# A change to a kernel

A Trainium2 kernel in Tile. Each change is traced through the code before it is run; then its result is given, and at the end why.

## The reference

~~~python
import math
import jax, jax.numpy as jnp
from jax import lax
import numpy as np
D_MODEL = 1024
BATCH = 1
SEQ = 1024
DEPTH = 1
CHUNK = 64
Q_BLOCK = 128
GLA_HEADS = 4
GLA_DK = 128
GLA_DV = 256
GLA_LOWRANK = 16
GLA_GATE_TEMP = 16.0
MLA_HEADS = 8
MLA_Q_LORA = 384
MLA_KV_LORA = 256
MLA_NOPE = 128
MLA_ROPE = 64
MLA_V = 128
ROPE_THETA = 10000.0
D_FF = ((8 * D_MODEL // 3 + 255) // 256) * 256
NORM_EPS = 1e-6
IN_SPLITS = (
    GLA_HEADS * GLA_DK,
    GLA_HEADS * GLA_DK,
    GLA_HEADS * GLA_DV,
    GLA_HEADS * GLA_DV,
    GLA_LOWRANK,
    MLA_Q_LORA,
    MLA_KV_LORA,
    MLA_ROPE,
)
D_IN = sum(IN_SPLITS)
GLA_WIDTH = GLA_HEADS * GLA_DV
MLA_WIDTH = MLA_HEADS * MLA_V
kernel_name = "hybrid_gla_mla_gated_sandwich_block"
def rms_norm(x, g):
    xf = x.astype(jnp.float32)
    y = xf * lax.rsqrt(jnp.mean(xf * xf, axis=-1, keepdims=True) + NORM_EPS)
    return (y * g.astype(jnp.float32)).astype(x.dtype)
def rope_tables(positions):
    inv_freq = 1.0 / (ROPE_THETA ** (jnp.arange(0, MLA_ROPE, 2, dtype=jnp.float32) / MLA_ROPE))
    ang = positions.astype(jnp.float32)[..., None] * inv_freq
    return jnp.cos(ang), jnp.sin(ang)
def apply_rope(x, cos, sin):
    half = x.shape[-1] // 2
    x1 = x[..., :half].astype(jnp.float32)
    x2 = x[..., half:].astype(jnp.float32)
    out = jnp.concatenate([x1 * cos - x2 * sin, x2 * cos + x1 * sin], axis=-1)
    return out.astype(x.dtype)
def gla_branch(h_q, h_k, h_v, h_g, h_a, w_a2, b_a2, gla_norm):
    B, S, _ = h_q.shape
    n_chunks = S // CHUNK
    f32 = jnp.float32
    q = h_q.reshape(B, S, GLA_HEADS, GLA_DK).astype(f32) * (GLA_DK ** -0.5)
    k = h_k.reshape(B, S, GLA_HEADS, GLA_DK).astype(f32)
    v = h_v.reshape(B, S, GLA_HEADS, GLA_DV).astype(f32)
    log_a = jax.nn.log_sigmoid((h_a @ w_a2 + b_a2).astype(f32)) / GLA_GATE_TEMP
    log_a = log_a.reshape(B, S, GLA_HEADS, GLA_DK)
    def to_chunks(t):
        return t.reshape(B, n_chunks, CHUNK, GLA_HEADS, t.shape[-1]).transpose(1, 0, 3, 2, 4)
    q, k, v, log_a = to_chunks(q), to_chunks(k), to_chunks(v), to_chunks(log_a)
    b = jnp.cumsum(log_a, axis=3)
    b_end = b[:, :, :, -1:, :]
    k_dec = k * jnp.exp(b_end - b)
    chunk_decay = jnp.exp(b_end[:, :, :, 0, :])
    def step(state, inp):
        qc, kc, vc, dc = inp
        state = dc[..., None] * state + jnp.einsum('bhck,bhcv->bhkv', kc, vc)
        out = jnp.einsum('bhck,bhkv->bhcv', qc, state)
        return state, out
    state0 = jnp.zeros((B, GLA_HEADS, GLA_DK, GLA_DV), f32)
    _, o = lax.scan(step, state0, (q, k_dec, v, chunk_decay))
    o = o.transpose(1, 0, 3, 2, 4).reshape(B, S, GLA_HEADS, GLA_DV)
    o = rms_norm(o, gla_norm)
    g = h_g.reshape(B, S, GLA_HEADS, GLA_DV).astype(f32)
    o = o * jax.nn.silu(g)
    return o.reshape(B, S, GLA_WIDTH).astype(h_q.dtype)
def mla_branch(c_q, c_kv, k_pe, cos, sin, q_norm, w_uq, kv_norm, w_ukv):
    B, S, _ = c_q.shape
    q = (rms_norm(c_q, q_norm) @ w_uq).reshape(B, S, MLA_HEADS, MLA_NOPE + MLA_ROPE)
    q_nope = q[..., :MLA_NOPE]
    q_pe = apply_rope(q[..., MLA_NOPE:], cos[:, :, None, :], sin[:, :, None, :])
    kv = (rms_norm(c_kv, kv_norm) @ w_ukv).reshape(B, S, MLA_HEADS, MLA_NOPE + MLA_V)
    k_nope = kv[..., :MLA_NOPE]
    v = kv[..., MLA_NOPE:]
    k_pe = apply_rope(k_pe, cos, sin)
    scale = (MLA_NOPE + MLA_ROPE) ** -0.5
    n_blocks = S // Q_BLOCK
    def blocks(t):
        return t.reshape(B, n_blocks, Q_BLOCK, MLA_HEADS, t.shape[-1]).transpose(1, 0, 2, 3, 4)
    key_chunk = jnp.arange(S) // CHUNK
    def attend(args):
        qn_b, qp_b, blk = args
        s = (jnp.einsum('bqhd,bkhd->bhqk', qn_b, k_nope)
             + jnp.einsum('bqhr,bkr->bhqk', qp_b, k_pe)).astype(jnp.float32) * scale
        q_chunk = (blk * Q_BLOCK + jnp.arange(Q_BLOCK)) // CHUNK
        mask = key_chunk[None, :] <= q_chunk[:, None]
        s = jnp.where(mask[None, None], s, -jnp.inf)
        p = jax.nn.softmax(s, axis=-1).astype(v.dtype)
        return jnp.einsum('bhqk,bkhd->bqhd', p, v)
    o = lax.map(attend, (blocks(q_nope), blocks(q_pe), jnp.arange(n_blocks)))
    return o.transpose(1, 0, 2, 3, 4).reshape(B, S, MLA_WIDTH)
def setup_inputs(seed: int = 0) -> dict:
    key = jax.random.key(seed)
    ks = jax.random.split(key, 24)
    f32 = jnp.float32
    def w(k, shape, fan_in):
        return jax.random.normal(k, shape, f32) * (fan_in ** -0.5)
    def gain(k, dim):
        return 1.0 + 0.02 * jax.random.normal(k, (DEPTH, dim), f32)
    x = jax.random.normal(ks[0], (BATCH, SEQ, D_MODEL), f32)
    offsets = jax.random.randint(ks[1], (BATCH, 1), 0, 4096, dtype=jnp.int32)
    positions = offsets + jnp.arange(SEQ, dtype=jnp.int32)[None, :]
    return {
        "x": x,
        "positions": positions,
        "pre_mix_norm": gain(ks[2], D_MODEL),
        "w_in": w(ks[3], (DEPTH, D_MODEL, D_IN), D_MODEL),
        "w_a2": w(ks[4], (DEPTH, GLA_LOWRANK, GLA_HEADS * GLA_DK), GLA_LOWRANK),
        "b_a2": 0.1 * jax.random.normal(ks[5], (DEPTH, GLA_HEADS * GLA_DK), f32),
        "gla_norm": gain(ks[6], GLA_DV),
        "w_o_gla": w(ks[7], (DEPTH, GLA_WIDTH, D_MODEL), GLA_WIDTH),
        "q_norm": gain(ks[8], MLA_Q_LORA),
        "w_uq": w(ks[9], (DEPTH, MLA_Q_LORA, MLA_HEADS * (MLA_NOPE + MLA_ROPE)), MLA_Q_LORA),
        "kv_norm": gain(ks[10], MLA_KV_LORA),
        "w_ukv": w(ks[11], (DEPTH, MLA_KV_LORA, MLA_HEADS * (MLA_NOPE + MLA_V)), MLA_KV_LORA),
        "w_o_mla": w(ks[12], (DEPTH, MLA_WIDTH, D_MODEL), MLA_WIDTH),
        "w_gate": w(ks[13], (DEPTH, D_MODEL, 2 * D_MODEL), D_MODEL),
        "b_gate": 0.02 * jax.random.normal(ks[14], (DEPTH, 2 * D_MODEL), f32),
        "w_out": w(ks[15], (DEPTH, D_MODEL, D_MODEL), D_MODEL),
        "post_mix_norm": gain(ks[16], D_MODEL),
        "pre_ffn_norm": gain(ks[17], D_MODEL),
        "w_ffn_gate": w(ks[18], (DEPTH, D_MODEL, D_FF), D_MODEL),
        "w_ffn_up": w(ks[19], (DEPTH, D_MODEL, D_FF), D_MODEL),
        "w_ffn_down": w(ks[20], (DEPTH, D_FF, D_MODEL), D_FF),
        "post_ffn_norm": gain(ks[21], D_MODEL),
    }
def reference(x, positions, pre_mix_norm, w_in, w_a2, b_a2, gla_norm, w_o_gla,
              q_norm, w_uq, kv_norm, w_ukv, w_o_mla, w_gate, b_gate, w_out,
              post_mix_norm, pre_ffn_norm, w_ffn_gate, w_ffn_up, w_ffn_down,
              post_ffn_norm):
    cos, sin = rope_tables(positions)
    split_points = list(np.cumsum(IN_SPLITS)[:-1])
    for l in range(DEPTH):
        h = rms_norm(x, pre_mix_norm[l])
        proj = h @ w_in[l]
        h_q, h_k, h_v, h_g, h_a, c_q, c_kv, k_pe = jnp.split(proj, split_points, axis=-1)
        y_a = gla_branch(h_q, h_k, h_v, h_g, h_a, w_a2[l], b_a2[l], gla_norm[l]) @ w_o_gla[l]
        y_b = mla_branch(c_q, c_kv, k_pe, cos, sin, q_norm[l], w_uq[l], kv_norm[l], w_ukv[l]) @ w_o_mla[l]
        gates = jax.nn.sigmoid(h @ w_gate[l] + b_gate[l])
        g_a, g_b = jnp.split(gates, 2, axis=-1)
        mixed = (g_a * y_a + g_b * y_b) @ w_out[l]
        x = x + rms_norm(mixed, post_mix_norm[l])
        h = rms_norm(x, pre_ffn_norm[l])
        f = (jax.nn.silu(h @ w_ffn_gate[l]) * (h @ w_ffn_up[l])) @ w_ffn_down[l]
        x = x + rms_norm(f, post_ffn_norm[l])
    return x
_drawn_inputs = setup_inputs
def setup_inputs(seed=0):
    import zlib
    import numpy as np
    out = dict(_drawn_inputs(seed))
    spreads = {}
    factors = {'gla_norm': 27.216,
     'q_norm': 8.0,
     'kv_norm': 8.0,
     'b_gate': 8.0,
     'post_mix_norm': 3.474,
     'pre_ffn_norm': 3.449,
     'post_ffn_norm': 16.398,
     'b_a2': 3.849}
    for name, (base, spread) in spreads.items():
        noise = np.random.default_rng([zlib.crc32(name.encode()), seed]).standard_normal(out[name].shape)
        drawn = base * np.exp(spread * noise) if base else spread * noise
        out[name] = __import__('jax').numpy.asarray(drawn.astype(out[name].dtype))
    for name, factor in factors.items():
        out[name] = (out[name] * factor).astype(out[name].dtype)
    return out
~~~

## The kernel

This version passes the check below. Parts that the changes do not touch are left out, as marked.

~~~python
import math
from contextlib import ExitStack
import concourse.bass as bass
import concourse.tile as tile
from concourse import mybir
F32 = mybir.dt.float32
F32R = mybir.dt.float32r
I32 = mybir.dt.int32
AF = mybir.ActivationFunctionType
ALU = mybir.AluOpType
AX = mybir.AxisListType
PSUM = bass.MemoryType.PSUM
DRAM = bass.MemoryType.DRAM
P = 128
D = 1024
KD = D // P
S = 1024
NT = S // P
H2 = 512
HEADS_A = 4
DV = 256
HEADS_B = 8
CQ = 3
CKV = 2
NOPE = 128
ROPE = 64
DFF = 2816
KF = DFF // P
KH = KF // 2
EPS = 1e-6
MASKED = -3.0e38
INV_FREQ_BITS = [
# ... lines 33 to 37 left out
G_PRE, G_PM, G_PF, G_PO, G_Q, G_KV, G_GLA, G_BG, G_INV, G_ONE = 0, 8, 16, 24, 32, 35, 37, 39, 55, 56
G_N = 57
C_ID, C_ONES, C_REV, C_CH = 0, 128, 256, 384
C_N = 414
NU = 34
NH = 13
NRAW = 7
NW = 7
NPRE = 16
HPRE = 14
def body(tc, a, out):
    nc = tc.nc
    act, dve, pe, pool, dma = nc.scalar, nc.vector, nc.tensor, nc.gpsimd, nc.sync.dma_start
    ctx = ExitStack()
    cp = ctx.enter_context(tc.tile_pool(name="cp", bufs=1))
    sp = ctx.enter_context(tc.tile_pool(name="sp", bufs=1))
    pp = ctx.enter_context(tc.tile_pool(name="pp", bufs=1, space=PSUM))
    dp = ctx.enter_context(tc.tile_pool(name="dp", bufs=1, space=DRAM))
    cnt = [0]
    def nm(s):
        cnt[0] += 1
        return f"{s}_{cnt[0]}"
    def U(shape, dt=F32, name="u"):
        return sp.tile(shape, dt, tag="u", name=nm(name), bufs=NU)
    def Hf(name="h", dt=F32, shape=(P, H2)):
        return sp.tile(list(shape), dt, tag="h", name=nm(name), bufs=NH)
    def A(shape=(P, 2, H2), name="pA"):
        return pp.tile(list(shape), F32, tag="A", name=nm(name), bufs=2)
    def B(shape=(P, H2), name="pB"):
        return pp.tile(list(shape), F32, tag="B", name=nm(name), bufs=4)
    def A1(name):
        return A(name=name)[:, 0]
    def tiny(n, name="ty"):
        return sp.tile([P, n], F32, tag="tiny", name=nm(name), bufs=16)
    def mm(o, l, r, start, stop, skip=False):
        pe.matmul(o, l, r, start=start, stop=stop, skip_group_check=skip)
    def mm3(o, l, r, first, last, skip=False):
        mm(o, l[0], r[0], first, False, skip)
        mm(o, l[0], r[1], False, False, skip)
        mm(o, l[1], r[0], False, last, skip)
    def split(src, h, l):
        act.copy(h, src)
        dve.tensor_tensor(l, src, h.bitcast(F32), op=ALU.subtract)
    def wraw(src):
        n = src.shape[-1]
        raw = sp.tile([P, H2], F32, tag="raw", name=nm("raw"), bufs=NRAW)[:, :n]
        dma(raw, src)
        return raw
    def wop(src):
        n = src.shape[-1]
        h = sp.tile([P, H2], F32R, tag="wh", name=nm("wh"), bufs=NW)[:, :n]
        l = sp.tile([P, H2], F32R, tag="wl", name=nm("wl"), bufs=NW)[:, :n]
        split(src, h, l)
        return h, l
    def wload(src, n=P):
        res = []
        w = src.shape[-1]
        for c in range(0, w, H2):
            e = min(w, c + H2)
            h, l = wop(wraw(src[:, c:e]))
            for k in range((e - c) // n):
                res.append((h[:, k * n:(k + 1) * n], l[:, k * n:(k + 1) * n]))
        return res
    def cols(t, sl):
        return t[0][:, sl], t[1][:, sl]
    def proj(o, w, acts, sl):
        for kt, t in enumerate(acts):
            mm3(o, w[kt], cols(t, sl), kt == 0, kt == len(acts) - 1)
    HS = [slice(0, 512), slice(512, 1024)]
    ALL = slice(0, H2)
    def run(gen, n=1):
        if gen is not None:
            for _ in range(n):
                if next(gen, None) is None:
                    return
    def finish(gen):
        for _ in gen:
            pass
    bg = []
    def back(n=1):
        while bg and n > 0:
            if next(bg[0], None) is None:
                bg.pop(0)
            else:
                n -= 1
    cst = cp.tile([P, C_N], F32, name="cst")
    gn = cp.tile([P, G_N], F32, name="gn")
    tc.keep_in_program_order(act.preload_act_table_set("trig_and_small"))
    ident = cst[:, C_ID:C_ID + P]
    ones = cst[:, C_ONES:C_ONES + P]
    mhalf = cp.tile([P, 1], F32, name="mhalf")
    pool.memset(mhalf, -0.5)
    def g(c):
        return gn[:, c:c + 1]
    def rpow(dst, src, n):
        pool.tensor_tensor(dst, src, mhalf.broadcast_to([P, n]), op=ALU.pow)
    def norm(sq, dim, box, want_tok=None, ps=B):
        pst = ps(name="p_nrm1")
        sqs = sq if isinstance(sq, list) else [sq]
        for j in range(4):
            for i, s in enumerate(sqs):
                mm(pst[:, 2 * j:2 * j + 2], s[:, j * P:(j + 1) * P], ones[:, 0:2], i == 0, i == len(sqs) - 1)
        v = tiny(4)
        dve.tensor_scalar(v, pst[:, 0:8:2], 1.0 / dim, EPS, op0=ALU.mult, op1=ALU.add)
        r = tiny(4) if want_tok is None else want_tok
        rpow(r, v, 4)
        yield 1
        yield 1
        pb = ps(name="p_nrm2")
        for j in range(4):
            mm(pb[:, j * P:(j + 1) * P], r[:, j:j + 1].broadcast_to([P, P]), ident, True, True)
        rb = Hf("rb")
        act.copy(rb, pb)
        box.append(rb)
    csD = dp.tile([2, 32, 1024], F32, name="csD")
    cnD = dp.tile([5, P, 1024], F32, name="cnD")
    kpD = dp.tile([2, P, 1024], F32, name="kpD")
    crD = dp.tile([5, 2, P, H2], F32, name="crD")
    krD = dp.tile([64, 1024], F32, name="krD")
    oD = dp.tile([8, P, 1024], F32, name="oD")
    ogD = dp.tile([8, P, 1024], F32, name="ogD")
    gaD = dp.tile([8, P, 1024], F32, name="gaD")
    maD = dp.tile([8, P, H2], F32, name="maD")
    mgD = dp.tile([2, 8, P, H2], F32, name="mgD")
    gbD = dp.tile([8, P, 1024], F32, name="gbD")
    omD = dp.tile([8, P, 1024], F32, name="omD")
    x1D = dp.tile([2, 8, P, H2], F32, name="x1D")
    p1D = dp.tile([2, 16, P, H2], F32, name="p1D")
    hnD = dp.tile([8, P, 1024], F32, name="hnD")
    fD = dp.tile([7, KH, P, H2], F32, name="fD")
    sD = dp.tile([4, 4, P, KH * P], F32, name="sD")
    def rotary():
        R = lambda: Hf("rr", F32, (P, 256))
        pos = Hf("pos", I32, (P, 256))
        dma(pos, a["pos"])
        MAGIC = 1.5 * 2 ** 23
        TWO_PI = 2 * math.pi
        PI1 = math.floor(TWO_PI * 2 ** 12) / 2 ** 12
        PI2 = math.floor((TWO_PI - PI1) * 2 ** 28) / 2 ** 28
        PI3 = TWO_PI - PI1 - PI2
        def rnd(src, scale):
            t, o = R(), R()
            dve.tensor_scalar(t, src, scale, MAGIC, op0=ALU.mult, op1=ALU.add)
            dve.tensor_scalar(o, t, MAGIC, None, op0=ALU.subtract)
            return o
        def fma(n, c, add):
            o = R()
            dve.scalar_tensor_tensor(o, n, c, add, op0=ALU.mult, op1=ALU.add)
            return o
        def turns(m, step):
            c = (step / TWO_PI) % 1.0
            c = c - round(c)
            ch = round(c * 2 ** 12) / 2 ** 12
            f = R()
            dve.tensor_scalar(f, m, ch, None, op0=ALU.mult)
            r = rnd(f, 1.0)
            o = R()
            dve.tensor_tensor(o, f, r, op=ALU.subtract)
            return fma(m, c - ch, o)
        def wrap(v):
            n = rnd(v, 1.0 / TWO_PI)
            v = fma(n, -PI1, v)
            v = fma(n, -PI2, v)
            return fma(n, -PI3, v)
# ... lines 202 to 235 left out
    sq = U([P, 1024], name="sq")
# ... lines 237 to 246 left out
        for i, sl in enumerate(pieces):
# ... lines 248 to 265 left out
    rtok = cp.tile([P, NT], F32, name="rtok")
# ... lines 267 to 281 left out
        elif kt in (1, 3):
# ... lines 283 to 312 left out
    rev = cp.tile([P, P + 30], F32R, name="rev")
    act.copy(rev, cst[:, C_REV:C_REV + P + 30])
    dec = cp.tile([P, HEADS_A, 2 * NT], F32, name="dec")
# ... lines 316 to 353 left out
    def op4(srcs, name):
        res = []
        for s in srcs:
            hl = U([P, 2, H2], F32R, name)
            split(s, hl[:, 0], hl[:, 1])
            res.append((hl[:, 0], hl[:, 1]))
        return res
    def bprod(o, w, bop, first=True):
        h, l = w
        for k in range(4):
            ksl = slice(k * P, (k + 1) * P)
            mm3(o, (h[:, ksl], l[:, ksl]), bop[k], first and k == 0, k == 3, not first)
    def wino(ops, slot, groups, npre):
        kept = {}
        def prep(gi):
            wn, m0, m1, use = groups[gi]
            r = [[wraw(a[wn][m][:, i * H2:(i + 1) * H2]) for i in range(2)] for m in (m0, m1)]
# ... lines 371 to 384 left out
        def flush(depth):
            while len(pend) > depth:
                w, f = pend.pop(0)
                f(w)
        def task0(src, f):
            pend.append((wop(src), f))
            flush(2)
        def early1(gi):
            wn, m0, m1, use = groups[gi]
            r = [wraw(a[wn][m0][:, i * H2:(i + 1) * H2]) for i in range(2)]
# ... lines 395 to 397 left out
            def f1(w):
                st["x"] = B(name="p_pre")
                bprod(st["x"], w, ops["b11"])
                p1 = Hf("p1")
                act.copy(p1, st["x"])
                dma(p1D[slot, gi], p1)
            def f2(w):
                bprod(st["x"], w, ops["b21"], False)
                use(0, st["x"])
            task0(r[0], f1)
# ... lines 408 to 410 left out
        def full(gi, d, nxt, side):
            use = groups[gi][3]
            st = {}
            def banks():
                if gi % 2:
                    st["y"], st["z"], st["w"], st["x"] = [B(name="p_wb") for _ in range(4)]
                else:
                    q1, q2 = A(name="p_wa"), A(name="p_wa")
                    st["y"], st["z"], st["w"], st["x"] = q1[:, 0], q1[:, 1], q2[:, 0], q2[:, 1]
            def f1(w):
                banks()
                bprod(st["x"], w, ops["b11"])
                st["p1"] = Hf("p1")
                act.copy(st["p1"], st["x"])
            def f6(w):
                if gi < npre:
                    banks()
                    st["p1"] = kept.pop(gi)
                st["u2"], st["u3"] = Hf("u2"), Hf("u3")
                bprod(st["y"], w, ops["t2"])
                dve.tensor_tensor(st["u2"], st["y"], st["p1"], op=ALU.add)
            def f2(w):
                bprod(st["x"], w, ops["b21"], False)
                use(0, st["x"])
            def f7(w):
                bprod(st["y"], w, ops["t3"], False)
                dve.tensor_tensor(st["u3"], st["y"], st["p1"], op=ALU.add)
                if gi < npre:
                    c22()
            def f5(w):
                bprod(st["z"], w, ops["t1"])
                if gi >= npre:
                    c22()
            def c22():
                c = Hf("c22")
                dve.tensor_tensor(c, st["z"], st["u3"], op=ALU.add)
                use(3, c)
            def f4(w):
                bprod(st["w"], w, ops["t4"])
                dve.tensor_tensor(st["u3"], st["w"], st["u3"], op=ALU.add)
                use(2, st["u3"])
            def f3(w):
                bprod(st["z"], w, ops["b22"], False)
                dve.tensor_tensor(st["u2"], st["z"], st["u2"], op=ALU.add)
                use(1, st["u2"])
            res = None
            def task(src, f):
                task0(src, f)
                if gi % 2 == 0:
                    side(gi)
            if gi >= npre:
                task(d["a11"], f1)
            task(d["s2"], f6)
            if gi >= npre:
                task(d["a12"], f2)
            for n, f in ((("s3", f7), ("s1", f5)) if gi >= npre else (("s1", f5), ("s3", f7))):
                task(d[n], f)
            if nxt is not None:
                res = prep(nxt)
            task(d["a22"], f4)
            task(d["s4"], f3)
            return res
        def early():
            for gi in range(npre):
                yield from early1(gi)
            flush(0)
        def rest(side=lambda gi: None):
            d = prep(0)
            for gi in range(len(groups)):
                d = full(gi, d, gi + 1 if gi + 1 < len(groups) else None, side)
            flush(0)
        return early(), rest, lambda: flush(0)
    def t_ops(ops, b11, b12, b21, b22):
        t3 = Hf("t3")
        dve.tensor_tensor(t3, b22, b12, op=ALU.subtract)
        if len(ops["b22"]) < 4:
            ops["b22"] += op4([b22], "b22")
        yield 1
        dve.tensor_tensor(b12, b12, b11, op=ALU.subtract)
        dve.tensor_tensor(b22, b22, b12, op=ALU.subtract)
        ops["t2"] += op4([b22], "t2")
        ops["t3"] += op4([t3], "t3")
        ops["t1"] += op4([b12], "t1")
        dve.tensor_tensor(b21, b21, b22, op=ALU.subtract)
        ops["t4"] += op4([b21], "t4")
        yield 1
    def spilled_ops(ops, src):
        for p in range(4):
            blk = []
            for q, j in ((p, 0), (p, 1), (p + 4, 0), (p + 4, 1)):
                t = Hf("hb")
                dma(t, src[q][:, HS[j]])
                blk.append(t)
            yield 1
            yield from t_ops(ops, *blk)
    def load4(src):
        t = Hf("ld")
        dma(t, src)
        return op4([t], "ld")[0]
    def down_sums():
        for p in range(4):
            for c in range(0, KH * P, H2):
                e = min(KH * P, c + H2)
                a11, a12, a21, a22 = [wraw(a["wfd"][2 * p + i][:, k * KH * P + c:k * KH * P + e]) for i in range(2) for k in range(2)]
                yield 1
                dve.tensor_tensor(a22, a21, a22, op=ALU.add)
                dve.tensor_tensor(a21, a11, a21, op=ALU.subtract)
                dve.tensor_tensor(a11, a22, a11, op=ALU.subtract)
                dve.tensor_tensor(a12, a12, a11, op=ALU.subtract)
                for i, t in enumerate((a22, a11, a21, a12)):
                    dma(sD[i, p][:, c:e], t)
                yield 1
    def latent_norm(i):
        m0, n, gcol = ((0, CQ, G_Q), (CQ, CKV, G_KV))[i]
        for j in range(2):
            ts = []
            for m in range(m0, m0 + n):
                t = Hf("cl")
                dma(t, crD[m, j])
                ts.append(t)
            yield 1
            for k, t in enumerate(ts):
                act.activation(t, t, AF.Square)
                if k:
                    dve.tensor_tensor(ts[0], ts[0], t, op=ALU.add)
            yield 1
            box = []
            yield from norm(ts[0], n * P, box)
            ts = []
            for m in range(m0, m0 + n):
                t = Hf("cl")
                dma(t, crD[m, j])
                ts.append(t)
            yield 1
            for k, t in enumerate(ts):
                dve.scalar_tensor_tensor(t, t, g(gcol + k), box[0], op0=ALU.mult, op1=ALU.mult)
                dma(cnD[m0 + k][:, HS[j]], t)
            yield 1
# ... lines 549 to 560 left out
    def rot_tables():
        c = U([P, 1024], name="cos")
        s = U([P, 1024], name="sin")
        for q in range(4):
            dma(c[32 * q:32 * q + 32], csD[0])
            dma(s[32 * q:32 * q + 32], csD[1])
        act.mul(s[0:64], s[0:64], -1.0)
        return c, s
# ... lines 569 to 601 left out
    QS = P ** -0.5
    def gla_scan(hd, vh):
# ... lines 604 to 606 left out
        def kvp(t):
# ... lines 608 to 621 left out
            return sh, sl
        def out(t, sh, sl):
            if t % 2 == 0:
                o[t // 2] = B((P, 2, DV), "p_o")
# ... lines 626 to 665 left out
    def v_proj(hd, vh):
        wv = wload(a["wv"][hd], DV)
        for t4 in range(2):
            ps = A((P, 4, DV), "p_v")
            for tt in range(4):
                for kt in range(KD):
                    mm3(ps[:, tt], cols(hn[kt][t4], slice(tt * P, (tt + 1) * P)), wv[kt], kt == 0, kt == KD - 1)
                if tt == 3:
                    vh.append((U([P, 4, DV], F32R, "vh"), U([P, 4, DV], F32R, "vl")))
                    split(ps, *vh[t4])
                yield 1
    def q_evict(ps):
        pv = ps.rearrange("p a (t e c) -> p (a t) e c", t=4, e=2)
        for e in range(2):
            csl = slice(64 * e, 64 * e + 64)
            act.activation(qm[e][0][:, :, csl], pv[:, :, e], AF.Copy, scale=QS)
            dve.scalar_tensor_tensor(qm[e][1][:, :, csl], pv[:, :, e], QS, qm[e][0][:, :, csl].bitcast(F32), op0=ALU.mult, op1=ALU.subtract)
    hops = dict(b11=[t[0] for t in hn[:4]], b21=[t[0] for t in hn[4:]], b22=[t[1] for t in hn[4:]],
                t1=[], t2=[], t3=[], t4=[])
    def lat_use(m0, m1):
        def use(i, src):
            t = Hf("cr")
            act.copy(t, src)
            dma(crD[(m0, m1)[i // 2], i % 2], t)
        return use
    def gate_use(m0, m1):
        def use(i, src):
            m = (m0, m1)[i // 2]
            t = Hf("gate")
            act.activation(t, src, AF.Sigmoid, bias=g(G_BG + m))
            dma((gaD[m] if m < 8 else gbD[m - 8])[:, HS[i % 2]], t)
        return use
    def og_use(m0, m1):
        o = {}
        def load(i):
            o[i] = Hf("o")
            dma(o[i], oD[(m0, m1)[i // 2]][:, HS[i % 2]])
        def use(i, src):
            t = Hf("sg")
            act.activation(t, src, AF.Silu)
            t2 = o.pop(i)
            dve.tensor_tensor(t, t, t2, op=ALU.mult)
            dma(ogD[(m0, m1)[i // 2]][:, HS[i % 2]], t)
# ... lines 709 to 716 left out
    for _ in v_proj(0, vs[0]):
        run(dgen)
    for _ in range(4):
        run(hpre)
        run(dgen)
    finish(dgen)
    hflush()
    ggen = spilled_ops(hops, hnD)
    sums = down_sums()
    for hd in range(HEADS_A):
        if hd:
            w = wload(a["wq"][hd])
            ps = A(name="p_q")
            for j in range(2):
                proj(ps[:, j], w, [t[j] for t in hn], ALL)
                finish(sgen)
                back()
            q_evict(ps)
        for e in range(2):
            rsl = slice(64 * e, 64 * e + 64)
            for t2 in range(4):
                tsl = slice(2 * t2, 2 * t2 + 2)
                split(kF[t2][rsl, :, hd * P:(hd + 1) * P], kdm[e][0][rsl, tsl], kdm[e][1][rsl, tsl])
        fill = v_proj(hd + 1, vs[hd + 1]) if hd + 1 < HEADS_A else hpre
        sgen = gla_scan(hd, vs[hd])
        for i in range(NT + 2):
            run(sgen)
            run(fill)
            if 2 <= i < 2 + 6:
                run(sums)
            if hd == HEADS_A - 1 and i >= 5:
                run(ggen)
        if hd + 1 < HEADS_A:
            finish(fill)
            back(2)
    back(100)
    for _ in hpre:
        finish(sgen)
        run(ggen)
    finish(ggen)
    lgen = [x for i in range(2) for x in [latent_norm(i)]]
    def side(gi):
        if gi >= 2:
            while lgen and next(lgen[0], None) is None:
                lgen.pop(0)
    hrest(side)
    for x in lgen:
        finish(x)
    def gla_out(j, ogs, use):
        for m in range(8):
            w = wload(a["wog"][m])
            ga = Hf("ga")
# ... lines 769 to 778 left out
    for i in range(5):
# ... lines 780 to 782 left out
        split(t, h, l)
        cn.append((h, l))
    kp = []
    for i in range(2):
        t = U([P, 1024], F32R, "kp")
        dma(t.bitcast(F32), kpD[i])
        kp.append(t)
    ct, st = rot_tables()
    SC = (NOPE + ROPE) ** -0.5
    qs, vv, qn, kn = {}, {}, {}, {}
    def pair_prep(pr):
        w = wload(a["wqp"][pr])
        q2 = [U([P, 1024], F32R, "qs") for _ in range(2)]
        for j in range(2):
# ... lines 797 to 803 left out
            ql = Hf("ql", F32R)
            act.copy(q2[0][:, HS[j]], r)
            dve.tensor_copy(q2[1][:, HS[j]], r)
            dve.tensor_tensor(ql, r, q2[0][:, HS[j]].bitcast(F32), op=ALU.subtract)
            for b in (0, 64):
                dma(q2[0][b + 32:b + 64, HS[j]].bitcast(F32), ql[b:b + 32].bitcast(F32))
                dma(q2[1][b:b + 32, HS[j]].bitcast(F32), ql[b + 32:b + 64].bitcast(F32))
            yield 1
        for hh in range(2):
            qs[2 * pr + hh] = q2[hh]
        yield from head_prep(2 * pr)
        w = wload(a["wv2"][pr], DV)
        v = [(U([P, 4, DV], F32R, "v2h"), U([P, 4, DV], F32R, "v2l")) for _ in range(2)]
# ... lines 817 to 826 left out
    def head_prep(hd):
        for name, d, c in (("wqn", qn, cn[:CQ]), ("wkn", kn, cn[CQ:])):
            w = wload(a[name][hd])
            t = (U([P, 1024], F32R, "qnh"), U([P, 1024], F32R, "qnl"))
            d[hd] = t
            for j in range(2):
                ps = B(name="p_" + name)
                proj(ps, w, c, HS[j])
                split(ps, t[0][:, HS[j]], t[1][:, HS[j]])
                yield 1
# ... lines 837 to 865 left out
        res = []
# ... lines 867 to 879 left out
    def av(hd, blk, ptt):
        po = B((P, 256), "p_av")
        for j in range(2 * blk + 2):
            th, tl = ptt[j // 2]
            vsl = slice((hd % 2) * P, (hd % 2) * P + P)
            v2 = vv[hd // 2][j // 4]
            mm3(po, (v2[0][:, j % 4, vsl], v2[1][:, j % 4, vsl]), (th[:, j % 2], tl[:, j % 2]), j == 0, j == 2 * blk + 1)
        bsl = slice(blk * 256, blk * 256 + 256)
        omf = Hf("omf", F32, (P, 256))
        act.copy(omf, po)
        dma(omD[hd][:, bsl], omf)
    finish(pair_prep(0))
    def prep_all():
        yield from head_prep(1)
        for pr in range(1, HEADS_B // 2):
            yield from pair_prep(pr)
            yield from head_prep(2 * pr + 1)
# ... lines 897 to 903 left out
    gen = prep_all()
# ... lines 905 to 927 left out
    def merge_ops():
        ptt = pt(pend[1], pend[2])
        yield 1
        av(pend[0], pend[1], ptt)
        yield 1
        yield from spilled_ops(mops, omD)
    mgen = merge_ops()
    def half0_ops():
        for n, k0 in (("b11", 0), ("b21", 4)):
            for kt in range(k0, k0 + 4):
                mops[n].append(load4(omD[kt][:, HS[0]]))
                if kt % 2:
                    yield 1
    h0gen = half0_ops()
    for i, _ in enumerate(gout):
# ... lines 943 to 947 left out
        def use(i, src):
            m, j = (m0, m1)[i // 2], i % 2
            gb = Hf("gb")
            dma(gb, gbD[m][:, HS[j]])
            if j == 0:
                ma = Hf("ma")
                dma(ma, maD[m])
            dve.tensor_tensor(gb, src, gb, op=ALU.mult)
            if j == 0:
                dve.tensor_tensor(gb, gb, ma, op=ALU.add)
            dma(mgD[j, m], gb)
        return use
    early, rest, _ = wino(mops, 0, [("wom", m, m + 1, merge_use(m, m + 1)) for m in range(0, 8, 2)], 4)
    for _ in early:
        run(mgen)
    finish(mgen)
    rest()
    def half_out(j, wname, acts, sl, nk, filler=None, mid=None):
        raw = [U([P, 2, H2], name="raw") for _ in range(4)]
        sq = Hf("sq")
# ... lines 968 to 987 left out
    def load_x(j):
        t = [U([P, 2, H2], name="xr") for _ in range(4)]
        for m in range(8):
            dma(t[m // 2][:, m % 2], a["xT"][m][:, HS[j]])
        return [t[m // 2][:, m % 2] for m in range(8)]
    def pre_ffn(j, raw, sq, xr):
        yield 1
        yield 1
        box = []
# ... lines 997 to 999 left out
        for m in range(8):
# ... lines 1001 to 1003 left out
            if m == 0:
                act.activation(sq2, raw[m], AF.Square)
            else:
                t = Hf()
                act.activation(t, raw[m], AF.Square)
                dve.tensor_tensor(sq2, sq2, t, op=ALU.add)
            yield 1
        yield 1
        box = []
        yield from norm([sq2], D, box)
        rb = box[0]
        for m in range(8):
            dve.scalar_tensor_tensor(raw[m], raw[m], g(G_PF + m), rb, op0=ALU.mult, op1=ALU.mult)
            if m % 2:
                yield 1
    x0 = load_x(0)
    mp = [load4(mgD[0, m]) for m in range(8)]
    ogs = []
    r0, s0 = half_out(0, "wout", mp, ALL, KD, lambda m: ogs.append(load4(ogD[m][:, HS[1]])))
    b11, b21 = [], []
    def chain0():
        yield from pre_ffn(0, r0, s0, x0)
        for k in range(4):
            b11.extend(op4([r0[k]], "b11"))
        yield 1
        for k in range(4):
            b21.extend(op4([r0[4 + k]], "b21"))
        yield 1
    c0 = chain0()
    mp = []
    def merge1(m, ga):
        t = Hf("mg")
        dma(t, mgD[1, m])
        dve.tensor_tensor(ga, ga, t, op=ALU.add)
        mp.extend(op4([ga], "mp"))
    for i, _ in enumerate(gla_out(1, ogs, merge1)):
        if i % 2:
            run(c0)
    r1, s1 = half_out(1, "wout", mp, ALL, KD, None, c0)
    finish(c0)
    x1 = load_x(1)
    fops = dict(b11=b11, b21=b21, b22=[], t1=[], t2=[], t3=[], t4=[])
    def ffn_ops():
        yield from pre_ffn(1, r1, s1, x1)
        for p in range(4):
            yield from t_ops(fops, r0[p], r1[p], r0[p + 4], r1[p + 4])
    fgen = ffn_ops()
    sg = {}
    def gate_of(mp_):
        def use(i, src):
            t = Hf("sg")
            act.activation(t, src, AF.Silu)
            sg[mp_, i] = t
        return use
    def up_of(mp_, pre):
        f = {}
        def load(i):
            if i == 1 and pre:
                f[0] = Hf("f11")
                dma(f[0], fD[0, mp_])
        def use(i, src):
            t = sg.pop((mp_, i))
            dve.tensor_tensor(t, src, t, op=ALU.mult)
            if i != 1:
                dma(fD[(0, 0, 1, 6)[i], mp_], t)
            if i or not pre:
                f[i] = t
            if i == 1:
                b11, b12, b21, b22 = [f.pop(k) for k in range(4)]
                ta, tb = U([P, 2, H2], name="ta"), U([P, 2, H2], name="tb")
                dve.tensor_tensor(ta[:, 0], b22, b12, op=ALU.subtract)
                dve.tensor_tensor(ta[:, 1], b12, b11, op=ALU.subtract)
                dve.tensor_tensor(tb[:, 0], b22, ta[:, 1], op=ALU.subtract)
                dve.tensor_tensor(tb[:, 1], b21, tb[:, 0], op=ALU.subtract)
                for k, o in ((3, ta[:, 0]), (5, ta[:, 1]), (2, tb[:, 0]), (4, tb[:, 1])):
                    dma(fD[k, mp_], o)
        use.load = load
        return use
    fgroups = []
    for mp_ in range(KH):
        fgroups.append(("wfg", mp_, mp_ + KH, gate_of(mp_)))
        fgroups.append(("wfu", mp_, mp_ + KH, up_of(mp_, 2 * mp_ + 1 < NPRE)))
    early, rest, _ = wino(fops, 1, fgroups, NPRE)
    for _ in early:
        run(fgen)
    finish(fgen)
    rest()
    H4 = H2 // 2
    QS4 = [slice(0, H4), slice(H4, H2)]
    def last_norm(j, raw, sq):
        box = []
        yield 1
        yield from norm(sq, D, box, ps=A1)
        rb = box[0]
        for m in range(8):
            xr = Hf("xr")
            dma(xr, x1D[j, m])
            dve.scalar_tensor_tensor(raw[m], raw[m], g(G_PO + m), rb, op0=ALU.mult, op1=ALU.mult)
            dve.tensor_tensor(raw[m], raw[m], xr, op=ALU.add)
            dma(out[m][:, HS[j]], raw[m])
            yield 1
    def load_set(n, res):
        for k in range(KH):
            res.append(load4(fD[n, k]))
            yield 1
    def weights(n, p):
        if n in (0, 1):
            return a["wfd"][2 * p][:, n * KH * P:(n + 1) * KH * P]
        if n == 4:
            return a["wfd"][2 * p + 1][:, KH * P:]
        return sD[{2: 1, 3: 2, 5: 0, 6: 3}[n], p]
    def prod(n, p, o, first, gens, sl=ALL):
        src = weights(n, p)
        for k0 in range(0, KH, 4):
            k1 = min(KH, k0 + 4)
            w = wload(src[:, k0 * P:k1 * P])
            for k in range(k0, k1):
                mm3(o[:, sl], w[k - k0], cols(ops[k], sl), first and k == 0, k == KH - 1, not first)
            for x in gens:
                run(x)
    def halves():
        t = [U([P, 2, H2], name="raw") for _ in range(2)]
        return [t[p // 2][:, p % 2] for p in range(4)]
    def square(box, src, sl=ALL):
        if not box:
            box.append(Hf("sq"))
            act.activation(box[0][:, sl], src, AF.Square)
        else:
            t = Hf("t")
            act.activation(t[:, sl], src, AF.Square)
            dve.tensor_tensor(box[0][:, sl], box[0][:, sl], t[:, sl], op=ALU.add)
    nxt = []
    finish(load_set(0, nxt))
    raw0, raw1, sq0, sq1 = [None] * 8, [None] * 8, [], []
    ln0 = None
    for n in range(7):
        ops, nxt = nxt, []
        loader = load_set(n + 1, nxt) if n < 6 else iter(())
        if n in (0, 4):
            bank = [A(name="p_wfd") for _ in range(2)]
            bank = [bank[p // 2][:, p % 2] for p in range(4)]
        elif n in (2, 5):
            bank = [B(name="p_wfd") for _ in range(4)]
        if n in (0, 1, 2, 3, 4):
            dst = halves()
        if n == 0:
            p1 = dst
        elif n == 2:
            u2 = dst
        elif n == 3:
            u3 = dst
        for p in range(4 if n < 6 else 2):
            prod(n, p, bank[p], n in (0, 2, 4, 5), (loader, ln0))
            if n == 0:
                act.copy(p1[p], bank[p])
            elif n == 1:
                square(sq0, bank[p])
                act.copy(dst[p], bank[p])
                raw0[2 * p] = dst[p]
            elif n in (2, 3):
                dve.tensor_tensor(dst[p], bank[p], p1[p], op=ALU.add)
            elif n == 4:
                dve.tensor_tensor(dst[p], bank[p], u3[p], op=ALU.add)
                raw0[2 * p + 1] = dst[p]
                square(sq0, dst[p])
            elif n == 5:
                dve.tensor_tensor(u3[p], bank[p], u3[p], op=ALU.add)
                raw1[2 * p + 1] = u3[p]
                square(sq1, u3[p])
            else:
                dve.tensor_tensor(u2[p], bank[p], u2[p], op=ALU.add)
                raw1[2 * p] = u2[p]
                square(sq1, u2[p])
        finish(loader)
        if n == 4:
            ln0 = last_norm(0, raw0, sq0)
    finish(ln0)
    sq1 = sq1[0]
    def finish4(q, sl, t):
        xr = [Hf("xr") for _ in range(4)]
        xr = [xr[m // 2][:, (m % 2) * H4:(m % 2) * H4 + H4] for m in range(8)]
        for m in range(8):
            dma(xr[m], x1D[1, m][:, sl])
        yield 1
        pst = A1("p_nrm1")
        for j in range(2):
            jsl = slice(sl.start + j * P, sl.start + j * P + P)
            mm(pst[:, 2 * j:2 * j + 2], sq1[:, jsl], ones[:, 0:2], True, False)
            mm(pst[:, 2 * j:2 * j + 2], t[:, jsl], ones[:, 0:2], False, True)
        v, r = tiny(2), tiny(2)
        dve.tensor_scalar(v, pst[:, 0:4:2], 1.0 / D, EPS, op0=ALU.mult, op1=ALU.add)
        rpow(r, v, 2)
        yield 1
        yield 1
        pb = A1("p_nrm2")[:, :H4]
        for j in range(2):
            mm(pb[:, j * P:(j + 1) * P], r[:, j:j + 1].broadcast_to([P, P]), ident, True, True)
        for m in range(8):
            d = raw1[m][:, sl]
            dve.scalar_tensor_tensor(d, d, g(G_PO + m), pb, op0=ALU.mult, op1=ALU.mult)
            (pool if m % 3 == 0 else dve).tensor_tensor(d, d, xr[m], op=ALU.add)
            dma(out[m][:, H2 + sl.start:H2 + sl.stop], d)
            if m % 2:
                yield 1
    def last(p, q, gen):
        sl = QS4[q]
        prod(6, p, bank[p], False, (gen,), sl)
        dve.tensor_tensor(u2[p][:, sl], bank[p][:, sl], u2[p][:, sl], op=ALU.add)
        raw1[2 * p] = u2[p]
        t = Hf("t")
        act.activation(t[:, sl], u2[p][:, sl], AF.Square)
        if p < 3:
            dve.tensor_tensor(sq1[:, sl], sq1[:, sl], t[:, sl], op=ALU.add)
        return t
    gen = None
    for q in range(2):
        last(2, q, gen)
        t = last(3, q, gen)
        if gen is not None:
            finish(gen)
        gen = finish4(q, QS4[q], t)
    finish(gen)
    ctx.close()
def _blocks(w, cols=128):
    import numpy as np
    k, m = w.shape
    return np.ascontiguousarray(w.reshape(k // 128, 128, m // cols, cols).transpose(2, 1, 0, 3).reshape(m // cols, 128, (k // 128) * cols))
def layout(inputs):
    import numpy as np
    f = {k: np.asarray(v) for k, v in inputs.items()}
    o = {}
# ... lines 1235 to 1264 left out
    o["wfu"] = _blocks(f["w_ffn_up"][0])
    o["wfd"] = _blocks(f["w_ffn_down"][0])
    gn = np.zeros((128, G_N), np.float32)
    for c, n in ((G_PRE, "pre_mix_norm"), (G_PM, "post_mix_norm"), (G_PF, "pre_ffn_norm"), (G_PO, "post_ffn_norm"),
# ... lines 1269 to 1271 left out
    gn[:, G_INV] = np.tile(np.array(INV_FREQ_BITS, np.uint32).view(np.float32), 4)
# ... lines 1273 to 1282 left out
def kernel(**inputs):
    import numpy as np
    import concourse.bacc as bacc
    from concourse.bass_utils import run_bass_kernel_spmd
    nc = bacc.Bacc("TRN2", target_bir_lowering=False, num_devices=1)
    arrays, aps = {}, {}
    for name, t in layout(inputs).items():
        arrays[f"in_{name}_dram"] = t
        aps[name] = nc.dram_tensor(f"in_{name}_dram", t.shape, mybir.dt.from_np(t.dtype), kind="ExternalInput").ap()
    out = nc.dram_tensor("out_0_dram", (8, 128, 1024), F32, kind="ExternalOutput").ap()
# ... lines 1293 to 1298 left out
~~~

## The check

Each version is built for the chip and then run in the instruction-level simulator with its race detector on. The run must end, and the outputs must be finite and agree with the reference within bounds. A version can fail by a data race, a semaphore race, a deadlock, NaN or inf, wrong values, a read of memory that it has not written, or a refusal by the build. The simulator fills memory that was never written with NaN and refuses most reads of bytes that still belong to an earlier tile. Tile gives a tile its slot at its first write; tiles of one tag take their slots in the order in which the code first writes them, while other ready work may be reordered; a deadlock over slots is found when the kernel is built. The race detector takes semaphore waits and drains, with what follows from them, as order. Queue order serves between TensorE's matmuls and transposes, except in the row-tile case below; on another engine it does not order a compute instruction's write after an earlier compute instruction's read, whatever the distance. It also counts as data races, when nothing orders them, two engines on one PSUM bank and 32-partition quadrant, reads included; two matmuls from different row tiles of one tiling mode into one bank and quadrant; and two Pool instructions in which different Q7 cores both read or both write the same 16 partitions, the cores being counted from each operand's start partition. A wait on an engine's compute instruction covers its earlier compute instructions. Most reads of SBUF or PSUM bytes last written under another tensor's name are refused, padding included.

## Change 1, to the kernel above

~~~diff
--- before.py
+++ after.py
@@ -65,8 +65,6 @@
         return pp.tile(list(shape), F32, tag="A", name=nm(name), bufs=2)
     def B(shape=(P, H2), name="pB"):
         return pp.tile(list(shape), F32, tag="B", name=nm(name), bufs=4)
-    def A1(name):
-        return A(name=name)[:, 0]
     def tiny(n, name="ty"):
         return sp.tile([P, n], F32, tag="tiny", name=nm(name), bufs=16)
     def mm(o, l, r, start, stop, skip=False):
@@ -131,8 +129,8 @@
         return gn[:, c:c + 1]
     def rpow(dst, src, n):
         pool.tensor_tensor(dst, src, mhalf.broadcast_to([P, n]), op=ALU.pow)
-    def norm(sq, dim, box, want_tok=None, ps=B):
-        pst = ps(name="p_nrm1")
+    def norm(sq, dim, box, want_tok=None):
+        pst = B(name="p_nrm1")
         sqs = sq if isinstance(sq, list) else [sq]
         for j in range(4):
             for i, s in enumerate(sqs):
@@ -143,7 +141,7 @@
         rpow(r, v, 4)
         yield 1
         yield 1
-        pb = ps(name="p_nrm2")
+        pb = B(name="p_nrm2")
         for j in range(4):
             mm(pb[:, j * P:(j + 1) * P], r[:, j:j + 1].broadcast_to([P, P]), ident, True, True)
         rb = Hf("rb")
@@ -164,7 +162,7 @@
     x1D = dp.tile([2, 8, P, H2], F32, name="x1D")
     p1D = dp.tile([2, 16, P, H2], F32, name="p1D")
     hnD = dp.tile([8, P, 1024], F32, name="hnD")
-    fD = dp.tile([7, KH, P, H2], F32, name="fD")
+    fD = dp.tile([8, KH, P, H2], F32, name="fD")
     sD = dp.tile([4, 4, P, KH * P], F32, name="sD")
     def rotary():
         R = lambda: Hf("rr", F32, (P, 256))
@@ -456,8 +454,7 @@
             res = None
             def task(src, f):
                 task0(src, f)
-                if gi % 2 == 0:
-                    side(gi)
+                side(gi)
             if gi >= npre:
                 task(d["a11"], f1)
             task(d["s2"], f6)
@@ -742,7 +739,7 @@
         for i in range(NT + 2):
             run(sgen)
             run(fill)
-            if 2 <= i < 2 + 6:
+            if i%2==0:
                 run(sums)
             if hd == HEADS_A - 1 and i >= 5:
                 run(ggen)
@@ -756,7 +753,7 @@
     finish(ggen)
     lgen = [x for i in range(2) for x in [latent_norm(i)]]
     def side(gi):
-        if gi >= 2:
+        if gi >= 2 and gi % 2 == 0:
             while lgen and next(lgen[0], None) is None:
                 lgen.pop(0)
     hrest(side)
@@ -1059,23 +1056,23 @@
         f = {}
         def load(i):
             if i == 1 and pre:
-                f[0] = Hf("f11")
-                dma(f[0], fD[0, mp_])
+                f[0] = Hf("f12")
+                dma(f[0], fD[7, mp_])
         def use(i, src):
             t = sg.pop((mp_, i))
             dve.tensor_tensor(t, src, t, op=ALU.mult)
-            if i != 1:
-                dma(fD[(0, 0, 1, 6)[i], mp_], t)
+            if i or pre:
+                dma(fD[(7, 0, 5, 6)[i], mp_], t)
             if i or not pre:
                 f[i] = t
             if i == 1:
-                b11, b12, b21, b22 = [f.pop(k) for k in range(4)]
+                b12, b11, b22, b21 = [f.pop(k) for k in range(4)]
                 ta, tb = U([P, 2, H2], name="ta"), U([P, 2, H2], name="tb")
-                dve.tensor_tensor(ta[:, 0], b22, b12, op=ALU.subtract)
                 dve.tensor_tensor(ta[:, 1], b12, b11, op=ALU.subtract)
                 dve.tensor_tensor(tb[:, 0], b22, ta[:, 1], op=ALU.subtract)
+                dve.tensor_tensor(ta[:, 0], b22, b12, op=ALU.subtract)
                 dve.tensor_tensor(tb[:, 1], b21, tb[:, 0], op=ALU.subtract)
-                for k, o in ((3, ta[:, 0]), (5, ta[:, 1]), (2, tb[:, 0]), (4, tb[:, 1])):
+                for k, o in ((1, tb[:, 0]), (2, ta[:, 0]), (3, tb[:, 1]), (4, ta[:, 1])):
                     dma(fD[k, mp_], o)
         use.load = load
         return use
@@ -1083,17 +1080,29 @@
     for mp_ in range(KH):
         fgroups.append(("wfg", mp_, mp_ + KH, gate_of(mp_)))
         fgroups.append(("wfu", mp_, mp_ + KH, up_of(mp_, 2 * mp_ + 1 < NPRE)))
+    def load_set(n, res):
+        for k in range(KH):
+            res.append(load4(fD[n, k]))
+            yield 1
     early, rest, _ = wino(fops, 1, fgroups, NPRE)
     for _ in early:
         run(fgen)
     finish(fgen)
-    rest()
+    nxt = []
+    loader = load_set(0, nxt)
+    cnt_side = [0]
+    def side(gi):
+        if gi == KF - 1:
+            cnt_side[0] += 1
+            if cnt_side[0] > 4:
+                run(loader, 3)
+    rest(side)
     H4 = H2 // 2
     QS4 = [slice(0, H4), slice(H4, H2)]
     def last_norm(j, raw, sq):
         box = []
         yield 1
-        yield from norm(sq, D, box, ps=A1)
+        yield from norm(sq, D, box)
         rb = box[0]
         for m in range(8):
             xr = Hf("xr")
@@ -1102,16 +1111,13 @@
             dve.tensor_tensor(raw[m], raw[m], xr, op=ALU.add)
             dma(out[m][:, HS[j]], raw[m])
             yield 1
-    def load_set(n, res):
-        for k in range(KH):
-            res.append(load4(fD[n, k]))
-            yield 1
     def weights(n, p):
-        if n in (0, 1):
-            return a["wfd"][2 * p][:, n * KH * P:(n + 1) * KH * P]
-        if n == 4:
+        if n in (0, 6):
+            k = n // 6
+            return a["wfd"][2 * p][:, k * KH * P:(k + 1) * KH * P]
+        if n == 3:
             return a["wfd"][2 * p + 1][:, KH * P:]
-        return sD[{2: 1, 3: 2, 5: 0, 6: 3}[n], p]
+        return sD[{1: 1, 2: 2, 4: 0, 5: 3}[n], p]
     def prod(n, p, o, first, gens, sl=ALL):
         src = weights(n, p)
         for k0 in range(0, KH, 4):
@@ -1132,52 +1138,53 @@
             t = Hf("t")
             act.activation(t[:, sl], src, AF.Square)
             dve.tensor_tensor(box[0][:, sl], box[0][:, sl], t[:, sl], op=ALU.add)
-    nxt = []
-    finish(load_set(0, nxt))
     raw0, raw1, sq0, sq1 = [None] * 8, [None] * 8, [], []
     ln0 = None
+    finish(loader)
     for n in range(7):
         ops, nxt = nxt, []
         loader = load_set(n + 1, nxt) if n < 6 else iter(())
-        if n in (0, 4):
-            bank = [A(name="p_wfd") for _ in range(2)]
-            bank = [bank[p // 2][:, p % 2] for p in range(4)]
-        elif n in (2, 5):
-            bank = [B(name="p_wfd") for _ in range(4)]
-        if n in (0, 1, 2, 3, 4):
+        if n == 0:
+            xb = [A(name="p_wfd") for _ in range(2)]
+            xb = [xb[p // 2][:, p % 2] for p in range(4)]
+        elif n in (1, 3, 4):
+            yb = [B(name="p_wfd") for _ in range(4)]
+        bank = xb if n in (0, 6) else yb
+        if n in (0, 1, 2, 3, 6):
             dst = halves()
         if n == 0:
             p1 = dst
+        elif n == 1:
+            u2 = dst
         elif n == 2:
-            u2 = dst
-        elif n == 3:
             u3 = dst
+        elif n == 6:
+            c11 = dst
         for p in range(4 if n < 6 else 2):
-            prod(n, p, bank[p], n in (0, 2, 4, 5), (loader, ln0))
+            prod(n, p, bank[p], n in (0, 1, 3, 4), (loader, ln0))
             if n == 0:
                 act.copy(p1[p], bank[p])
-            elif n == 1:
-                square(sq0, bank[p])
-                act.copy(dst[p], bank[p])
-                raw0[2 * p] = dst[p]
-            elif n in (2, 3):
+            elif n in (1, 2):
                 dve.tensor_tensor(dst[p], bank[p], p1[p], op=ALU.add)
+            elif n == 3:
+                dve.tensor_tensor(dst[p], bank[p], u3[p], op=ALU.add)
+                raw1[2 * p + 1] = dst[p]
+                square(sq1, dst[p])
             elif n == 4:
-                dve.tensor_tensor(dst[p], bank[p], u3[p], op=ALU.add)
-                raw0[2 * p + 1] = dst[p]
-                square(sq0, dst[p])
+                dve.tensor_tensor(u3[p], bank[p], u3[p], op=ALU.add)
+                raw0[2 * p + 1] = u3[p]
+                square(sq0, u3[p])
             elif n == 5:
-                dve.tensor_tensor(u3[p], bank[p], u3[p], op=ALU.add)
-                raw1[2 * p + 1] = u3[p]
-                square(sq1, u3[p])
+                dve.tensor_tensor(u2[p], bank[p], u2[p], op=ALU.add)
+                raw0[2 * p] = u2[p]
+                square(sq0, u2[p])
             else:
-                dve.tensor_tensor(u2[p], bank[p], u2[p], op=ALU.add)
-                raw1[2 * p] = u2[p]
-                square(sq1, u2[p])
+                square(sq1, bank[p])
+                act.copy(c11[p], bank[p])
+                raw1[2 * p] = c11[p]
         finish(loader)
-        if n == 4:
+        if n == 5:
             ln0 = last_norm(0, raw0, sq0)
-    finish(ln0)
     sq1 = sq1[0]
     def finish4(q, sl, t):
         xr = [Hf("xr") for _ in range(4)]
@@ -1185,7 +1192,7 @@
         for m in range(8):
             dma(xr[m], x1D[1, m][:, sl])
         yield 1
-        pst = A1("p_nrm1")
+        pst = B(name="p_nrm1")
         for j in range(2):
             jsl = slice(sl.start + j * P, sl.start + j * P + P)
             mm(pst[:, 2 * j:2 * j + 2], sq1[:, jsl], ones[:, 0:2], True, False)
@@ -1195,7 +1202,7 @@
         rpow(r, v, 2)
         yield 1
         yield 1
-        pb = A1("p_nrm2")[:, :H4]
+        pb = B(name="p_nrm2")[:, :H4]
         for j in range(2):
             mm(pb[:, j * P:(j + 1) * P], r[:, j:j + 1].broadcast_to([P, P]), ident, True, True)
         for m in range(8):
@@ -1205,23 +1212,24 @@
             dma(out[m][:, H2 + sl.start:H2 + sl.stop], d)
             if m % 2:
                 yield 1
-    def last(p, q, gen):
+    def last(p, q, gens):
         sl = QS4[q]
-        prod(6, p, bank[p], False, (gen,), sl)
-        dve.tensor_tensor(u2[p][:, sl], bank[p][:, sl], u2[p][:, sl], op=ALU.add)
-        raw1[2 * p] = u2[p]
+        prod(6, p, xb[p], False, gens, sl)
         t = Hf("t")
-        act.activation(t[:, sl], u2[p][:, sl], AF.Square)
+        act.activation(t[:, sl], xb[p][:, sl], AF.Square)
+        act.copy(c11[p][:, sl], xb[p][:, sl])
+        raw1[2 * p] = c11[p]
         if p < 3:
             dve.tensor_tensor(sq1[:, sl], sq1[:, sl], t[:, sl], op=ALU.add)
         return t
     gen = None
     for q in range(2):
-        last(2, q, gen)
-        t = last(3, q, gen)
+        last(2, q, (ln0, gen))
+        t = last(3, q, (ln0, gen))
         if gen is not None:
             finish(gen)
         gen = finish4(q, QS4[q], t)
+        finish(ln0)
     finish(gen)
     ctx.close()
 def _blocks(w, cols=128):
~~~

### Trace

1. The diff, in its order.
- `A1` goes. `norm` loses `ps` and takes both PSUM tiles from tag B.
- `fD` grows from 7 to 8 planes (DRAM).
- `full`'s `task` calls `side(gi)` for every gi. The latent `side` gets `gi % 2 == 0` itself.
- The GLA loop's guard on `run(sums)` goes from `2 <= i < 2 + 6` to `i%2==0`. This touches the `raw` tag and `sD`.
- `up_of` swaps the token halves and renumbers the planes of `fD`.
- `load_set` moves up and is partly run from a `side` in the last FFN group (tags h and u).
- `weights`, the bank choice, `first` and the destinations in the down product are reordered. `xb` (tag A) lives from n=0 to the end.
- `last_norm` starts after n=5, `finish4` uses tag B, and `last` copies to `c11` from PSUM.

2. Does any printed line still need `A1` or `ps=`? `last_norm` and `finish4` are both changed, and no printed call passes `ps`. Callers may sit in left-out parts such as pre_ffn or gla_out; nothing is guessed about those.

3. Is the parity move neutral for `hrest(side)`? Before, `side` ran on even gi and acted for gi >= 2. Now it runs on all gi and acts for gi >= 2 and even. The same calls result. The printed `rest()` calls use the default lambda.

4. Does the new guard drive `sums` far enough? In `down_sums`, `for p in range(4)` encloses `for c in range(0, KH * P, H2)`. KH = 22 // 2 = 11, so KH * P = 1408 and c takes 0, 512, 1024, which is 3 chunks. Each chunk has a `yield 1` after its four `wraw` loads and another after its four DMAs into `sD`. That gives 4 * 3 * 2 = 24 yields.
- Old guard: i = 2..7, six runs per head over 4 heads, so 24. This agrees exactly with the yields.
- New guard: `range(NT + 2)` is i = 0..9, and even i are 0, 2, 4, 6, 8. Five runs per head over 4 heads give 20.

5. Where does the generator stand after 20 runs? Run 1 loads (p=0, c=0). Run 2 writes its sums and yields. Run 18 ends (p=2, c=1024). Run 19 loads (p=3, c=0) and run 20 writes `sD[0..3, 3][:, 0:512]`. The iterations (p=3, c=512) and (p=3, c=1024) are never emitted. Is there a later driver? After the loop come `back(100)`, the `hpre` loop with `finish(sgen)` and `run(ggen)`, `finish(ggen)`, and `lgen`. `finish(fill)` covers v_proj, and the last head's fill is `hpre`. No printed line runs or finishes `sums` again. Some main-level lines are left out, but the old count being exactly 24 shows the passing code needs no such line.

6. Who reads those columns? `weights(1, 3)` returns `sD[1, 3]`. In `prod(1, 3, ...)` k0 takes 0, 4, 8. The first `wload(src[:, 0:512])` reads written data. The second, `src[:, 512:1024]`, goes through `wraw`'s DMA from `sD[1, 3]`, columns that no instruction has written. The third reads 1024:1408, likewise unwritten. The planes for n = 2, 4 and 5 have the same hole at p=3. `split` then passes the bytes to the TensorE operands, so they reach yb[3], u2[3], and outputs m=6 and 7. The hole depends on no schedule.

7. Is the swapped Winograd algebra right? `b12, b11, b22, b21 = f[0..3]` exchanges the token halves. Planes: 0 = b11, 1 = t2, 2 = t3, 3 = t4, 4 = t1, 5 = b22, 6 = b21. Weights: n=0 gives a11, n=1 gives s2 = sD[1], n=2 gives s3 = sD[2], n=3 gives a22, n=4 gives s1 = sD[0], n=5 gives s4 = sD[3], n=6 gives a12. Each pairs with its operand. The results C21 and C11 go to raw1, and C22 and C12 to raw0, which matches the exchange. Plane 7 holds f[0] for the `pre` groups only: `if i or pre` writes it and `load` reads it. The write precedes the load when `load` is called after the early pass; that call is in left-out lines.

8. Accumulation flags: `first` is true for n = 0, 1, 3, 4. n=2 adds to n=1's yb, n=5 to n=4's, and n=6 to n=0's xb. The Trainium skill says that ScalarE reads and writes leave the has_written bits alone and that a first matmul in that bank clears them. Both A slots stay with xb, and norm now uses B, so no start lands in those banks. Tag A takes 2 * 2 banks and B takes 4, 8 in all.

9. B slots in n=6: yb's last read is the n=5 `dve.tensor_tensor(u2[p], bank[p], ...)`, emitted before `ln0` first writes `pst`. ln0 and finish4 hold at most a couple of the four slots, since `finish(ln0)` precedes the first run of `gen`.

10. Does the early loader risk a slot deadlock or a premature read? In gi = 21 `side` is called seven times, and calls 5, 6 and 7 run 3 loads each, so k = 0..8. `fD[0, k]` for k <= 8 was issued in groups up to gi = 17. k = 9 and 10 follow in `finish(loader)`, after `rest`. At call 5 f1, f6 and f2 are already emitted, leaving 16 operand tiles of u plus 3 new ones out of 34. On h, about 8 long-lived tiles plus short `ld` tiles fit in 13. In the down loop u peaks near 28.

11. Weighing. Everything in the down product's reordering checks out on the printed lines. The `sums` guard does not: 20 runs against 24 yields leave columns 512:1408 of `sD[:, 3]` unwritten, and n=1, p=3 loads them. That is certain on every schedule and is met before any output. It is forecast to show as a read of DRAM never written. If the simulator only carries its NaN fill onward, NaN would be the symptom of the same fault.

Verdict before the run: it reads memory that it has not written, or goes out of bounds (chance of passing: 5 in 100).

### Result

The version produced NaN or inf.

~~~text
NonfiniteError: sD_87 has 65536 nan elements, 100%
~~~

## Trying a fix

Steps 4 to 6 found this fault: the tensor `sD_87` is `sD`, and 65536 = 128 * 512 is one `wraw` load of `sD[1, 3][:, 512:1024]`, all NaN. The repair must supply the four missing runs of `sums`, before the first read of `sD`.

~~~diff
--- before.py
+++ after.py
@@ -752,4 +752,5 @@
         run(ggen)
     finish(ggen)
+    finish(sums)
     lgen = [x for i in range(2) for x in [latent_norm(i)]]
     def side(gi):
~~~

After 20 runs no chunk is half done, so `finish(sums)` emits the last two whole chunks and columns 512:1408 of `sD[:, 3]` get written. `hpre` has ended by then, so the four `raw` tiles of a chunk fit in the seven slots, and `hrest` loads only afterwards. What remains is a fault that the NaN hid, in the exchanged planes or in the calls of `load` in left-out lines; the trace's pairing makes that unlikely. Chance of passing: 90 in 100.

The patched version passed the check.

The run confirms that the four missing runs of `sums` were the fault and that nothing fatal lay behind it in the simulator; the patched version was not run on a chip. The patch cures the fault and keeps every line of the change. It gives up the place of the last four steps inside the GLA loop: they now follow `finish(ggen)`. The guard `if i%2==0:` could be mended instead, to give six runs per head.

## Why change 1 failed

A generator emits only the steps that its callers draw, and in the simulator the bytes of a DRAM tile that no emitted instruction wrote hold the NaN fill. The first half of the rule is Python's as the code uses it; the second comes from the check's description. Before the change `2 <= i < 2 + 6` drew exactly as many steps as `down_sums` yields.

A chip is harmed too (not run): it would multiply by whatever DRAM held in place of the weight sums.

The trace in hindsight. The cause was right, but the form expected first was not: step 11 says "forecast to show as a read of DRAM never written", while the run reported NaN, which the same step named as the alternative. Steps 4 to 6 decided it.

Step 6 understates the reach with "outputs m=6 and 7". `square` adds `raw0[6]`, `raw0[7]` and `raw1[7]` into `sq0` and `sq1`, and the norms carry these sums to all eight m of both halves, while `raw1[6]` itself uses no `sD` plane.

Step 2 rests on left-out callers and step 7 on the left-out call of `load`. The pass of the patched version supports both, and shows that the slots of steps 9 and 10 suffice.

To carry over. When a guard that advances a generator changes, count its true trips over all loops and compare them with the generator's yields; then look for a later `finish` before trusting the DRAM it fills.
